# Startup modulation row sums moved from four PSUM banks to four 32-partition groups of one bank, with the row copies and transposes that follow

A Trainium2 kernel in raw Bass, reviewed for correctness before it was run.

## The reference

~~~python
import jax, jax.numpy as jnp
from jax import lax
import numpy as np
D_MODEL = 1024
BATCH = 1
SEQ = 128
DEPTH = 2
DEC_BATCH = 1
DEC_SEQ = 512
PAST_LEN = 128
GRID_W = 64
RET_HEADS = 4
RET_DK = 128
RET_DV = 256
RET_QK_W = RET_HEADS * RET_DK
RET_V_W = RET_HEADS * RET_DV
RET_CHUNK = 128
NA_HEADS = 8
NA_DH = 64
NA_W = NA_HEADS * NA_DH
NA_WIN_H = 8
NA_WIN_W = 16
Q_BLOCK = 128
D_FF = -(-8 * D_MODEL // (3 * 256)) * 256
ROPE_BASE = 10000.0
EPS = 1e-6
IN_WIDTHS = (RET_QK_W, RET_QK_W, RET_V_W, RET_V_W, NA_W, NA_W, NA_W)
IN_WIDTH = sum(IN_WIDTHS)
kernel_name = 'hybrid_retention_natten_diffusion_step'
def rmsnorm(x, g):
    xf = x.astype(jnp.float32)
    y = xf * lax.rsqrt(jnp.mean(xf * xf, axis=-1, keepdims=True) + EPS)
    return (y * g.astype(jnp.float32)).astype(x.dtype)
def adaln(cvec, w_ada, b_ada):
    return jnp.split(jax.nn.silu(cvec) @ w_ada + b_ada, 6, axis=-1)
def modulate(h, shift, scale):
    return h * (1 + scale[:, None, :]) + shift[:, None, :]
def project_in(hm, w_in):
    b, l = hm.shape[:2]
    points = [int(p) for p in np.cumsum(IN_WIDTHS)[:-1]]
    rq, rk, rv, rg, nq, nk, nv = jnp.split(hm @ w_in, points, axis=-1)
    return (rq.reshape(b, l, RET_HEADS, RET_DK), rk.reshape(b, l, RET_HEADS, RET_DK),
            rv.reshape(b, l, RET_HEADS, RET_DV), rg,
            nq.reshape(b, l, NA_HEADS, NA_DH), nk.reshape(b, l, NA_HEADS, NA_DH),
            nv.reshape(b, l, NA_HEADS, NA_DH))
def rope_2d(x):
    l = x.shape[1]
    t = jnp.arange(l)
    row = (t // GRID_W).astype(jnp.float32)
    col = (t % GRID_W).astype(jnp.float32)
    n_freq = x.shape[-1] // 4
    inv = ROPE_BASE ** (-jnp.arange(n_freq, dtype=jnp.float32) / n_freq)
    ang = jnp.concatenate([row[:, None] * inv, col[:, None] * inv], axis=-1)
    cos = jnp.cos(ang)[None, :, None, :]
    sin = jnp.sin(ang)[None, :, None, :]
    x1, x2 = jnp.split(x.astype(jnp.float32), 2, axis=-1)
    return jnp.concatenate([x1 * cos - x2 * sin, x1 * sin + x2 * cos], axis=-1).astype(x.dtype)
def retention_chunked(q, k, v, log_gamma, s0):
    b, l, h, dk = q.shape
    dv = v.shape[-1]
    n = l // RET_CHUNK
    pos = jnp.arange(RET_CHUNK, dtype=jnp.float32)
    rel = pos[:, None] - pos[None, :]
    decay_in = jnp.where(rel >= 0, jnp.exp(log_gamma[:, None, None] * jnp.maximum(rel, 0.0)), 0.0)
    xi = jnp.exp(log_gamma[:, None] * (pos + 1.0)).T[None, :, :, None]
    zeta = jnp.exp(log_gamma[:, None] * (RET_CHUNK - 1.0 - pos)).T[None, :, :, None]
    g_chunk = jnp.exp(log_gamma * RET_CHUNK)[None, :, None, None]
    def chunks(a):
        return jnp.moveaxis(a.reshape(b, n, RET_CHUNK, *a.shape[2:]), 1, 0)
    def step(s, inp):
        qc, kc, vc = inp
        scores = jnp.einsum('bnhd,bmhd->bhnm', qc, kc) * decay_in
        inner = jnp.einsum('bhnm,bmhe->bnhe', scores, vc)
        cross = jnp.einsum('bnhd,bhde->bnhe', qc, s) * xi
        s_new = g_chunk * s + jnp.einsum('bmhd,bmhe->bhde', kc * zeta, vc)
        return s_new, inner + cross
    s_fin, out = lax.scan(step, s0, (chunks(q), chunks(k), chunks(v)))
    return jnp.moveaxis(out, 0, 1).reshape(b, l, h, dv), s_fin
def retention_bidir(q, k, v, log_g, s0_f, s0_b):
    y_f, s_f = retention_chunked(q, k, v, log_g[0], s0_f)
    fl = lambda a: jnp.flip(a, axis=1)
    y_b, s_b = retention_chunked(fl(q), fl(k), fl(v), log_g[1], s0_b)
    return y_f + fl(y_b), s_f, s_b
def retention_output(y, gate, gn_gain):
    b, l = y.shape[:2]
    mu = jnp.mean(y, axis=-1, keepdims=True)
    var = jnp.mean(jnp.square(y - mu), axis=-1, keepdims=True)
    yn = ((y - mu) * lax.rsqrt(var + EPS)).reshape(b, l, RET_V_W) * gn_gain.astype(jnp.float32)
    return (jax.nn.silu(gate.astype(jnp.float32)) * yn).astype(gate.dtype)
def context_attention(q, k, v):
    b, lc, h, d = q.shape
    nb = lc // Q_BLOCK
    qb = jnp.moveaxis(q.reshape(b, nb, Q_BLOCK, h, d), 1, 0)
    def blk(qi):
        s = jnp.einsum('bqhd,bkhd->bhqk', qi, k).astype(jnp.float32)
        p = jax.nn.softmax(s, axis=-1).astype(v.dtype)
        return jnp.einsum('bhqk,bkhd->bqhd', p, v)
    o = lax.map(blk, qb)
    return jnp.moveaxis(o, 0, 1).reshape(b, lc, h * d)
def neighbourhood_attention(q, k, v, k_ctx, v_ctx, rpb):
    b, l, h, d = q.shape
    rows = l // GRID_W
    wh = min(NA_WIN_H, rows)
    ww = NA_WIN_W
    n_keys = wh * ww
    cols = jnp.arange(GRID_W)
    col_start = jnp.clip(cols - ww // 2, 0, GRID_W - ww)
    key_cols = col_start[:, None] + jnp.arange(ww)[None, :]
    col_off = key_cols - cols[:, None] + (NA_WIN_W - 1)
    q_rows = jnp.moveaxis(q.reshape(b, rows, GRID_W, h, d), 1, 0)
    def row_block(args):
        r, qr = args
        row_start = jnp.clip(r - wh // 2, 0, rows - wh)
        key_rows = row_start + jnp.arange(wh)
        idx = (key_rows[None, :, None] * GRID_W + key_cols[:, None, :]).reshape(GRID_W * n_keys)
        kw = jnp.take(k, idx, axis=1).reshape(b, GRID_W, n_keys, h, d)
        vw = jnp.take(v, idx, axis=1).reshape(b, GRID_W, n_keys, h, d)
        row_off = key_rows - r + (NA_WIN_H - 1)
        bias = rpb[:, row_off[:, None, None], col_off[None, :, :]]
        bias = jnp.transpose(bias, (0, 2, 1, 3)).reshape(h, GRID_W, n_keys).astype(jnp.float32)
        s_loc = jnp.einsum('bwhd,bwkhd->bhwk', qr, kw).astype(jnp.float32) + bias
        s_ctx = jnp.einsum('bwhd,bshd->bhws', qr, k_ctx).astype(jnp.float32)
        p = jax.nn.softmax(jnp.concatenate([s_loc, s_ctx], axis=-1), axis=-1).astype(v.dtype)
        return (jnp.einsum('bhwk,bwkhd->bwhd', p[..., :n_keys], vw)
                + jnp.einsum('bhws,bshd->bwhd', p[..., n_keys:], v_ctx))
    o = lax.map(row_block, (jnp.arange(rows), q_rows))
    return jnp.moveaxis(o, 0, 1).reshape(b, l, h * d)
def swiglu(h, wg, wu, wd):
    return (jax.nn.silu(h @ wg) * (h @ wu)) @ wd
def block_tail(x, hm, y_ret, y_na, g1, sh2, sc2, g2, w_ret_out, w_na_out, w_gate, w_o,
               n_post_mix, n_pre_ffn, n_post_ffn, w_ffn_gate, w_ffn_up, w_ffn_down):
    g_ret, g_na = jnp.split(jax.nn.sigmoid(hm @ w_gate), 2, axis=-1)
    mixed = (g_ret * (y_ret @ w_ret_out) + g_na * (y_na @ w_na_out)) @ w_o
    x = x + g1[:, None, :] * rmsnorm(mixed, n_post_mix)
    hf = modulate(rmsnorm(x, n_pre_ffn), sh2, sc2)
    return x + g2[:, None, :] * rmsnorm(swiglu(hf, w_ffn_gate, w_ffn_up, w_ffn_down), n_post_ffn)
def setup_inputs(seed: int = 0) -> dict:
    key = jax.random.key(seed)
    ks = jax.random.split(key, 24)
    f32 = jnp.float32
    nrm = lambda k, shape, s: jax.random.normal(k, shape, f32) * s
    gamma0 = 1.0 - 2.0 ** (-5.0 - np.arange(RET_HEADS, dtype=np.float32))
    logit0 = jnp.asarray(np.log(gamma0 / (1.0 - gamma0)), f32)
    return {
        'x_prompt': nrm(ks[0], (BATCH, SEQ, D_MODEL), 1.0),
        'x_sample': nrm(ks[1], (DEC_BATCH, DEC_SEQ, D_MODEL), 1.0),
        'cache_na_k': nrm(ks[2], (DEC_BATCH, DEPTH, PAST_LEN, NA_HEADS, NA_DH), 1.0),
        'cache_na_v': nrm(ks[3], (DEC_BATCH, DEPTH, PAST_LEN, NA_HEADS, NA_DH), 1.0),
        'state_ret': nrm(ks[4], (DEC_BATCH, DEPTH, 2, RET_HEADS, RET_DK, RET_DV), 0.5),
        'c': nrm(ks[5], (DEC_BATCH, D_MODEL), 1.0),
        'c_ctx': nrm(ks[6], (D_MODEL,), 1.0),
        'w_ada': nrm(ks[7], (DEPTH, D_MODEL, 6 * D_MODEL), 0.5 * D_MODEL ** -0.5),
        'b_ada': nrm(ks[8], (DEPTH, 6 * D_MODEL), 0.01),
        'norm_pre_mix': 1.0 + nrm(ks[9], (DEPTH, D_MODEL), 0.05),
        'norm_post_mix': 1.0 + nrm(ks[10], (DEPTH, D_MODEL), 0.05),
        'norm_pre_ffn': 1.0 + nrm(ks[11], (DEPTH, D_MODEL), 0.05),
        'norm_post_ffn': 1.0 + nrm(ks[12], (DEPTH, D_MODEL), 0.05),
        'w_in': nrm(ks[13], (DEPTH, D_MODEL, IN_WIDTH), D_MODEL ** -0.5),
        'ret_decay_logit': logit0[None, None, :] + nrm(ks[14], (DEPTH, 2, RET_HEADS), 0.1),
        'ret_gn_gain': 1.0 + nrm(ks[15], (DEPTH, RET_V_W), 0.05),
        'na_rpb': nrm(ks[16], (DEPTH, NA_HEADS, 2 * NA_WIN_H - 1, 2 * NA_WIN_W - 1), 0.02),
        'w_ret_out': nrm(ks[17], (DEPTH, RET_V_W, D_MODEL), RET_V_W ** -0.5),
        'w_na_out': nrm(ks[18], (DEPTH, NA_W, D_MODEL), NA_W ** -0.5),
        'w_gate': nrm(ks[19], (DEPTH, D_MODEL, 2 * D_MODEL), D_MODEL ** -0.5),
        'w_o': nrm(ks[20], (DEPTH, D_MODEL, D_MODEL), D_MODEL ** -0.5),
        'w_ffn_gate': nrm(ks[21], (DEPTH, D_MODEL, D_FF), D_MODEL ** -0.5),
        'w_ffn_up': nrm(ks[22], (DEPTH, D_MODEL, D_FF), D_MODEL ** -0.5),
        'w_ffn_down': nrm(ks[23], (DEPTH, D_FF, D_MODEL), D_FF ** -0.5),
    }
def reference(x_prompt, x_sample, cache_na_k, cache_na_v, state_ret, c, c_ctx, w_ada, b_ada,
              norm_pre_mix, norm_post_mix, norm_pre_ffn, norm_post_ffn, w_in, ret_decay_logit,
              ret_gn_gain, na_rpb, w_ret_out, w_na_out, w_gate, w_o, w_ffn_gate, w_ffn_up,
              w_ffn_down):
    f32 = jnp.float32
    q_scale = NA_DH ** -0.5
    k_scale = RET_DK ** -0.5
    x = x_prompt
    b_p = x.shape[0]
    k_list, v_list, s_list = [], [], []
    for l in range(DEPTH):
        sh1, sc1, g1, sh2, sc2, g2 = adaln(c_ctx[None, :], w_ada[l], b_ada[l])
        hm = modulate(rmsnorm(x, norm_pre_mix[l]), sh1, sc1)
        rq, rk, rv, rg, nq, nk, nv = project_in(hm, w_in[l])
        log_g = jax.nn.log_sigmoid(ret_decay_logit[l].astype(f32))
        s0 = jnp.zeros((b_p, RET_HEADS, RET_DK, RET_DV), f32)
        y, s_f, s_b = retention_bidir(rq.astype(f32), rk.astype(f32) * k_scale, rv.astype(f32),
                                      log_g, s0, s0)
        y_ret = retention_output(y, rg, ret_gn_gain[l])
        y_na = context_attention(nq * q_scale, nk, nv)
        x = block_tail(x, hm, y_ret, y_na, g1, sh2, sc2, g2, w_ret_out[l], w_na_out[l], w_gate[l],
                       w_o[l], norm_post_mix[l], norm_pre_ffn[l], norm_post_ffn[l],
                       w_ffn_gate[l], w_ffn_up[l], w_ffn_down[l])
        k_list.append(nk)
        v_list.append(nv)
        s_list.append(jnp.stack([s_f, s_b], axis=1).astype(x_prompt.dtype))
    y_prompt = x
    new_cache_na_k = jnp.stack(k_list, axis=1)
    new_cache_na_v = jnp.stack(v_list, axis=1)
    new_state_ret = jnp.stack(s_list, axis=1)
    x = x_sample
    for l in range(DEPTH):
        sh1, sc1, g1, sh2, sc2, g2 = adaln(c, w_ada[l], b_ada[l])
        hm = modulate(rmsnorm(x, norm_pre_mix[l]), sh1, sc1)
        rq, rk, rv, rg, nq, nk, nv = project_in(hm, w_in[l])
        rq = rope_2d(rq)
        rk = rope_2d(rk)
        log_g = jax.nn.log_sigmoid(ret_decay_logit[l].astype(f32))
        y, _, _ = retention_bidir(rq.astype(f32), rk.astype(f32) * k_scale, rv.astype(f32), log_g,
                                  state_ret[:, l, 0].astype(f32), state_ret[:, l, 1].astype(f32))
        y_ret = retention_output(y, rg, ret_gn_gain[l])
        y_na = neighbourhood_attention(nq * q_scale, nk, nv, cache_na_k[:, l], cache_na_v[:, l],
                                       na_rpb[l])
        x = block_tail(x, hm, y_ret, y_na, g1, sh2, sc2, g2, w_ret_out[l], w_na_out[l], w_gate[l],
                       w_o[l], norm_post_mix[l], norm_pre_ffn[l], norm_post_ffn[l],
                       w_ffn_gate[l], w_ffn_up[l], w_ffn_down[l])
    y_sample = x
    return (y_prompt, y_sample, new_cache_na_k, new_cache_na_v, new_state_ret)
_drawn_inputs = setup_inputs
def setup_inputs(seed=0):
    import zlib
    import numpy as np
    out = dict(_drawn_inputs(seed))
    spreads = {}
    factors = {'norm_post_ffn': 2.787, 'na_rpb': 45.981}
    for name, (base, spread) in spreads.items():
        noise = np.random.default_rng([zlib.crc32(name.encode()), seed]).standard_normal(out[name].shape)
        drawn = base * np.exp(spread * noise) if base else spread * noise
        out[name] = __import__('jax').numpy.asarray(drawn.astype(out[name].dtype))
    for name, factor in factors.items():
        out[name] = (out[name] * factor).astype(out[name].dtype)
    return out
~~~

## The kernel before

This version passed the check below.

Parts that the change does not touch are left out, as marked.

~~~python
from contextlib import ExitStack
import numpy as np
import concourse.bass as bass
from concourse import mybir
P = 128
D = 1024
KD = D // P
NS, NP_ = 512, 128
T = NS + NP_
HALF = T // 2
DEPTH = 2
RH, DV = 4, 256
NPAIR = 4
GW, GR = 64, 8
WIN = 16
DFF = 2816
FB = DFF // 256
ADA = 6 * KD
SLAB = 1024
RING, MORE = 4, 4
AHEAD = 3
TILES = T // P
CUT = 3 * P
PER_LAYER = 138
SLABS = DEPTH * PER_LAYER
WIDE, W_O, LAST = 58, 64, 130
ADA_RING = 4
EPS = 1e-6
K_SCALE = P ** -0.5
Q_SCALE = 64 ** -0.5
BIG = 1e30
# ... lines 32 to 34 left out
ACT = mybir.ActivationFunctionType
ALU = mybir.AluOpType
N_PRE_MIX, N_POST_MIX, N_PRE_FFN, N_POST_FFN, GN, B_ADA = (KD * i for i in range(6))
NPAR = 11 * KD
SH1, SC1, G1, SH2, SC2, G2 = (KD * i for i in range(6))
ADA_ORDER = [a + c for c in range(KD) for a in (SC1, SH1)] + [a + c for a in (G1, SC2, SH2, G2) for c in range(KD)]
BLOCKS = [(0, 2, 0), (0, 3, 1), (1, 3, 1), (2, 2, 2)]
KIND_W = [256, 384, 256]
KIND_AT = [0, 384, 896]
STRIP_AT = [128, 0, 0]
BIASW = 1280
PLACE = [{0: 1, 1: 2, "ctx": 0}, {0: 1, 1: 2, 2: 3, "ctx": 0}, {2: 1, 3: 2, 1: 3, "ctx": 0}, {2: 1, 3: 2, "ctx": 0}]
STEPS = NPAIR * 10
DIAG, CTX_DIAG = 384, 896
ORDER = (4, 0, 1, 2, 3)
RELW = 2 * NS
# ... lines 51 to 57 left out
class Units(Tally):
# ... lines 59 to 63 left out
    def take(self):
        self.eng.wait_ge(self.free[self.count % 2], self.count // 2)
        return self.tile()
# ... lines 67 to 69 left out
    def get(self):
        self.eng.wait_ge(self.ready, self.count + 1)
        return self.tile()
# ... lines 73 to 77 left out
def build(nc, x_in, w_main, w_first, w_ada, params, decay, state_in, ctx_k, ctx_v, biases, ccol, cvec,
# ... lines 79 to 81 left out
    with ctx:
        arena0 = -(-nc.sbuf_base // 32) * 32
        room = nc.sbuf_usable_end - arena0
        nc.alloc_sbuf_tensor("arena", [P, (room - 64) // 4], F32)
# ... lines 86 to 93 left out
        def sem(name):
            return ctx.enter_context(nc.semaphore(name))
# ... lines 96 to 105 left out
        zpos = fixed("zpos", [P, 2])
        ident = fixed("ident", [P, P])
        par = fixed("par", [P, DEPTH, NPAR])
        NL = DEPTH * 2 * RH
# ... lines 110 to 112 left out
        zh = fixed("zh", [P, 2])
        mod = fixed("mod", [P, DEPTH, 6 * KD, 2])
        am1 = fixed("am1", [P, DEPTH, KD, 2])
        am2 = fixed("am2", [P, DEPTH, KD, 2])
        gm1 = fixed("gm1", [P, DEPTH, KD, 2])
        gm2 = fixed("gm2", [P, DEPTH, KD, 2])
        epsc = fixed("epsc", [P, 1])
        cc = fixed("cc", [P, KD, 2])
        flag = fixed("flag", [P, 1])
        flag_a = fixed("flag_a", [P, 1])
# ... lines 123 to 126 left out
        Z = top[0]
# ... lines 128 to 136 left out
        B = KD * T * 4
# ... lines 138 to 166 left out
        nva = n0.p
        nv = n0("nv", [P, 5, NPAIR, 4, 64], F32R)
        HI, LO = (0, 3), (1, 2)
        gate_at = n0.p - Z
        nqk = [[n0(f"{n}{i}", [P, T], F32R) for n in ("nqh", "nql", "nkh", "nkl")] for i in range(2)]
        gate4 = Map(gate_at)("gate4", [P, 4, T])
        ckh = n0("ckh", [P, NPAIR, P], F32R); ckl = n0("ckl", [P, NPAIR, P], F32R)
        cv_ = n0("cv_", [P, NPAIR, 4, 64], F32R)
        cvh, cvl = cv_[:, :, 0::3, :], cv_[:, :, 1:3, :]
        pch = n0("pch", [P, P], F32R); pcl = n0("pcl", [P, P], F32R)
        nkst = n0("nkst", [P, 2, P])
        bias = [n0(f"bias{i}", [P, BIASW]) for i in range(2)]
        s_at = n0.p - Z
        s = n0("s", [P, 2, NS])
        c0 = Map(s_at)
        ckr = c0("ckr", [P, NPAIR, P]); cvr = c0("cvr", [P, NS])
        ada_at = ((room - Z) // 32) * 32 - (ADA_RING + 1) * D * 4
        assert n0.p - Z <= ada_at
        n1 = Map(ada_at)
        pth = n1("pth", [P, 2, 2, NS], F32R); ptl = n1("ptl", [P, 2, 2, NS], F32R)
        nvst = Map(n1.p - Z)("nvst", [P, NS])
        avs = n1("avs", [P, T])
        a0 = Map(ada_at)
        ada = [a0(f"ada{i}", [P, D]) for i in range(ADA_RING)]
        junk = a0("junk", [P, D])
        g0 = Map(ada_at)
        gains = g0("gains", [P, 2, D])
        xs = [g0(f"xs{i}", [P, D]) for i in range(2)]
        zs = g0("zs", [P, KD, P])
        t0 = Map(0)
        t1 = [t0(f"t1_{i}", [P, D]) for i in range(2)]
        u0 = Map(2 * B)
        xu = u0("xu", [P, TILES, D])
        xt = at("xt", [P, KD, T], Z)
        wf = [at(f"first{k}", [P, 2 * D], k * 2 * D * 4) if k < 5 else u0(f"first{k}", [P, 2 * D]) for k in range(KD)]
        mrows = u0("mrows", [P, 2 * D])
        m1 = Map(B)
        m1.p = nva
        ynh = m1("ynh", [P, NPAIR, T], F32R); ynl = m1("ynl", [P, NPAIR, T], F32R)
        m1.p += 4 * T * 4
        mtmp = m1("mtmp", [P, T])
        mh, ml = hmh, hml
        e0 = Map(m1.p - Z)
        for s_ in range(RING, RING + MORE):
            raw_at = e0.p - Z
            wl.append(e0(f"wl{s_}", [P, SLAB], F32R))
            raw.append(Map(raw_at)(f"raw{s_}", [P, SLAB]))
            wh.append(e0(f"wh{s_}", [P, SLAB], F32R))
        assert e0.p - Z <= ada_at
        f0 = Map(2 * B)
        hidh = f0("hidh", [P, 2, 2, T], F32R); hidl = f0("hidl", [P, 2, 2, T], F32R)
        sig = f0("sig", [P, T])
        assert f0.p <= m1.p
        unit = [ctx.enter_context(nc.psum_tensor(f"unit{i}", [P, 2, 512], F32)) for i in range(2)]
        sc = [ctx.enter_context(nc.psum_tensor(f"sc{i}", [P, 512], F32)) for i in range(2)]
        tp = [ctx.enter_context(nc.psum_tensor(f"tp{i}", [P, 512], F32)) for i in range(2)]
        def sems(names):
            return [sem(n) for n in names.split()]
        w_in, w_hi, w_lo = ([sem(f"{n}{i}") for i in range(RING + MORE)] for n in ("w_in", "w_hi", "w_lo"))
        first_in = [sem(f"first_in{k}") for k in range(KD)]
        cc_ready, sums_ready, rows_1, rows_2, turned = sems("cc_ready sums_ready rows_1 rows_2 turned")
        early_in, csb_in, zv_ready = sems("early_in csb_in zv_ready")
        ada_more = [sem(f"ada_more{i}") for i in range(ADA_RING)]
        unit_ready = sem("unit_ready")
        unit_free = [sem(f"unit_free{i}") for i in range(2)]
        unit_hi, const_in, cv_load, const_set, ada_done, cs_ready, mod_ready = sems("unit_hi const_in cv_load const_set ada_done cs_ready mod_ready")
        ss_ready, rt_ready, rr_ready, xn_ready, xs_ready = sems("ss_ready rt_ready rr_ready xn_ready xs_ready")
        tr_ready, tr_free, hmh_ready, hm_ready, z_ready, zh_ready, hm0_ready = sems("tr_ready tr_free hmh_ready hm_ready z_ready zh_ready hm0_ready")
        wo_done, gm_ready, rows_out, gains_in = sems("wo_done gm_ready rows_out gains_in")
        yv_ready, ysd_ready, yn_scaled, x_saved, x_back = sems("yv_ready ysd_ready yn_scaled x_saved x_back")
        lg_e, lg_z, dst_ready, dexp_ready, swap_ready, roped, qk_hi, qk_ready = sems("lg_e lg_z dst_ready dexp_ready swap_ready roped qk_hi qk_ready")
# ... lines 238 to 253 left out
        def halves(ap):
            return ap.rearrange("p (a b) -> p a b", a=2)
        def flat(ap):
            return ap.rearrange("p a b -> p (a b)")
        def heads_of(ap, pairs=2):
# ... lines 259 to 263 left out
        STREAMS = ((0, slice(0, NS)), (1, slice(NS, T)))
        EARLY, CONSTS = 16 * 4, 16 * 3
# ... lines 266 to 269 left out
        LIN_AT = [[3, 5, 7, 10]] * (NPAIR - 1) + [[3, 6, 9, 12]]
# ... lines 271 to 289 left out
        def _(pe):
            U = Units(pe, unit, unit_ready, unit_free)
# ... lines 292 to 333 left out
            def turn_tile():
                i = tiles.count
                pe.wait_ge(xs_ready, i + 1)
                if i >= 2:
                    pe.wait_ge(tr_free, i - 1)
                if by_two(i - 2):
                    pe.wait_ge(zv_ready, halves_of(i - 2))
                of = xu[:, i, :] if i < TILES else xs[i % 2][:, :]
                for c in range(KD):
                    mm = pe.transpose(banks(i)[c // 4][:, c % 4 * P:(c % 4 + 1) * P], of[:, c * P:(c + 1) * P], ident[:, :])
                mm.then_inc(tr_ready, 1)
                tiles.add()
            def first_columns(norm):
                units = []
                for n in range(2):
                    w, _, _ = slab(P)
                    u = U.take()
                    units.append((u, w))
                    U.add()
                    for k in range(KD):
                        if n == 0 and k % 4 == 0:
                            pe.wait_ge(hm_ready, norm * 2 * TILES + 5 + k // 4)
                        if n == 0 and k == 4:
                            turn_tile()
                        product(u[:, 0, 0:CUT], w(k), [t[:, k, 0:CUT] for t in (hmh, hml)], k == 0, k == KD - 1)
                turn_tile()
                for n, (u, w) in enumerate(units):
                    for k in range(KD):
                        if n == 0 and k % 4 == 0:
                            pe.wait_ge(hm_ready, (norm + 1) * 2 * TILES - 1 + k // 4)
                        mm = product(u[:, 1, 0:T - CUT], w(k), [t[:, k, CUT:T] for t in (hmh, hml)], k == 0, k == KD - 1)
                    mm.then_inc(unit_ready, 1)
                    slab_done.append((unit_ready, U.count - 1 + n))
            pe.wait_ge(const_set, 1)
            pe.wait_ge(cc_ready, 1)
            for k in range(KD):
                pe.wait_ge(first_in[k], 16)
                for n in range(4):
                    mm = pe.matmul(unit[n // 2][0:2, n % 2, :], cc[:, k, :], wf[k][:, n * 512:(n + 1) * 512],
                                   start=k == 0, stop=k == KD - 1)
                if k == 4:
                    pe.wait_ge(early_in, EARLY)
                for _ in range((0, 0, 0, 0, 2, 2, 1, 0)[k]):
                    turn_tile()
            mm.then_inc(sums_ready, 1)
            for half, done in enumerate((rows_1, rows_2)):
                pe.wait_ge(done, 1)
                for c in range(KD * half, KD * half + KD):
                    mm = pe.transpose(unit[0][:, 0, 2 * c:2 * c + 2], mrows[0:2, c * P:(c + 1) * P], ident[0:2, 0:2])
            mm.then_inc(turned, 1)
            def two_columns():
                units = []
                for _ in range(2):
                    w, _, _ = slab(P)
                    units.append((U.take(), w))
                    U.add()
                for k in range(KD):
                    pe.wait_ge(hm0_ready, k + 1)
                    for u, w in units:
                        for h in range(2):
                            mm = product(u[:, h, 0:HALF], w(k), [t[:, k, h * HALF:(h + 1) * HALF] for t in (hmh, hml)], k == 0, k == KD - 1)
                        if k == KD - 1:
                            mm.then_inc(unit_ready, 1)
                for n in range(2):
                    slab_done.append((unit_ready, U.count - 1 + n))
            for l in range(DEPTH):
                def turn_head():
                    pe.wait_ge(yn_scaled, heads.count)
                    pe.wait_ge(p_full, heads.count * 5)
                    u = U.take()
                    for t in range(TILES):
                        for c in range(2):
                            out = u[:, c, t * P:(t + 1) * P] if t < 4 else sc[0][:, c * P:(c + 1) * P]
                            mm = pe.transpose(out, y[:, t, c * P:(c + 1) * P], ident[:, :])
                    U.give(mm)
                for h in range(RH):
                    if h == 0:
                        if l:
                            first_columns(2 * l - 1)
                        else:
                            two_columns()
                    else:
                        column()
                        column()
                        turn_head()
                    values()
                    pe.wait_ge(qk_ready, heads.count * 2 + 2)
                    pe.transpose(tp[0][:, 0:P], ks[:, NS:T], ident[:, :]).then_inc(kt_ready, 1)
                    def score(n):
                        i = ORDER[n]
# ... lines 424 to 449 left out
                    for t in range(4):
                        out = u[:, t // 2, t % 2 * DV:(t % 2 + 1) * DV]
                        for i in range(4):
                            if t == 0:
                                pe.wait_ge(p_ready, heads.count * 5 + i + 2)
                            at_ = slice(i * NS + t * P, i * NS + (t + 1) * P)
                            product(out, (ph[:, at_], pl[:, at_]), (vh[:, i, :], vl[:, i, :]), i == 0, False)
                        for d in range(2):
                            at_ = slice(t * P, (t + 1) * P)
                            mm = product(out, (qdh[:, d, at_], qdl[:, d, at_]), (s0h[:, d, :], s0l[:, d, :]), False, d == 1)
                    U.give(mm)
# ... lines 461 to 477 left out
                lin, av = U.tile(), U.tile(1)
# ... lines 479 to 493 left out
                def score(g):
# ... lines 495 to 500 left out
                    nqh, nql, nkh, nkl = nqk[p % 2]
                    rows = slice(64 * hh, 64 * hh + 64)
                    if j < 4:
                        first, tiles, _ = BLOCKS[j]
                        n = tiles * P
                        q = [t[rows, j * P:(j + 1) * P] for t in (nqh, nql)]
                        product(sc[g % 2][:, 0:n], q, [t[rows, first * P:first * P + n] for t in (nkh, nkl)], True, True)
                        mm = product(sc[g % 2][:, n:n + P], q, [t[rows, p, :] for t in (ckh, ckl)], True, True)
                    else:
                        mm = product(sc[g % 2][:, 0:P], [t[rows, NS:T] for t in (nqh, nql)],
                                     [t[rows, NS:T] for t in (nkh, nkl)], True, True)
                    mm.then_inc(nsc_ready, 1)
                def turn(g):
# ... lines 514 to 518 left out
                    for i, t in enumerate(tiles):
                        to = PLACE[j][t] if j < 4 else 0
                        mm = pe.transpose(tp[g % 2][:, to * P:(to + 1) * P], s[:, g % 2, i * P:(i + 1) * P], ident[:, :])
                    mm.then_inc(t_ready, 1)
                def weigh(head, group):
# ... lines 524 to 530 left out
                    else:
# ... lines 532 to 536 left out
                        for i in range(2):
                            at_ = slice((i + 1) * P, (i + 2) * P)
                            parts.append((vals(group * 2 + i), both, pth[:, group, :, at_], ptl[:, group, :, at_]))
                    for i, (val, out, hi, lo) in enumerate(parts):
# ... lines 541 to 584 left out
                def mixer_part(u, t, ks):
                    cols = slice(t * P, (t + 1) * P)
                    for k in ks:
                        if k == len(parts):
# ... lines 589 to 591 left out
                        for h in range(2):
                            ns = slice(h * 512, h * 512 + 512)
                            mm = product(u[:, h, :], (mh[:, k, cols], ml[:, k, cols]), (hi[:, 0, ns], lo[:, 0, ns]),
                                         k == 0, k == KD - 1)
# ... lines 596 to 657 left out
        def _(sp):
            def weights(i):
# ... lines 660 to 667 left out
                sp.dma_start(raw[slot[i]][:, :], w_main[i]).then_inc(w_in[slot[i]], 16)
            sp.dma_start(cc[:, :, :], ccol).then_inc(cv_load, 16)
            for k in range(KD):
                if k == KD - 1:
                    for i in range(2):
                        weights(i)
                sp.dma_start(wf[k][:, :], w_first[k]).then_inc(first_in[k], 16)
            for i in range(2, SLABS):
                weights(i)
        @block.gpsimd
        def _(g):
            g.memset(epsc[:, :], EPS).then_inc(const_set, 1)
            g.dma_start(x[:, :, :], x_in).then_inc(x_back, 16)
            for to, of in ((lt[:, 5, :], decay), (ident[:, :], ident_in), (par[:, :, :], params), (zpos[:, :], zpos_in)):
                g.dma_start(to, of).then_inc(early_in, 16)
            for to, of in ((rel[:, :], rel_in), (pos[:, :, :], pos_in), (rope[:, :, :], rope_in)):
# ... lines 684 to 760 left out
        def _(act):
            U = Units(act, unit, unit_ready, unit_free)
# ... lines 763 to 781 left out
                if i > TILES:
                    act.wait_ge(hm_ready, 2 * (i - TILES) - 1)
                for c in range(4 if by_two(i) else KD):
                    if c == 4:
                        act.wait_ge(hm_ready, 2 * (i - TILES))
                    a = act.activation(zs[:, c, :], banks(i)[c // 4][:, c % 4 * P:(c % 4 + 1) * P], ACT.Identity,
                                       scale=scale[:, c, n:n + 1], bias=shift[:, c, n:n + 1])
                a.then_inc(tr_free, 1)
                act.wait_ge(tr_free, i + 1)
                act.activation(hmh[:, 0:4, t * P:(t + 1) * P], zs[:, 0:4, :], ACT.Copy).then_inc(hmh_ready, 1)
                if by_two(i):
                    act.wait_ge(zv_ready, halves_of(i))
                act.activation(hmh[:, 4:8, t * P:(t + 1) * P], zs[:, 4:8, :], ACT.Copy).then_inc(hmh_ready, 1)
                tiles.add()
            def head_root():
                act.wait_ge(yv_ready, heads.count)
                act.activation(y_sd[:, :], y_mv[:, :, 1], ACT.Sqrt, bias=epsc[:, 0:1]).then_inc(ysd_ready, 1)
            act.wait_ge(cv_load, 16)
            act.activation(cc[:, :, :], cc[:, :, :], ACT.Silu).then_inc(cc_ready, 1)
            act.wait_ge(const_set, 1)
            act.wait_ge(lg_z, 1)
            act.activation(lt[:, 0, :], lt[:, 1, :], ACT.Exp, scale=-1.0).then_inc(lg_e, 1)
            act.wait_ge(x_back, 16)
            for t in range(TILES):
                root(x[:, t, :], xu[:, t, :], ss2, rt2, t)
            for t in range(TILES):
                if t == TILES - 1:
                    split(2)
                act.wait_ge(tr_ready, t + 1)
                for c in range(2):
                    a = act.activation(xt[:, c * 4:c * 4 + 4, t * P:(t + 1) * P],
                                       banks(t)[c][:, :].rearrange("p (c n) -> p c n", c=4), ACT.Copy)
                a.then_inc(tr_free, 1)
                tiles.add()
            act.wait_ge(sums_ready, 1)
            act.activation(mrows[0:2, 0:D], flat(unit[0][0:2, :, :]), ACT.Copy).then_inc(rows_1, 1)
            for c in range(KD):
                act.wait_ge(z_ready, c + 1)
                act.activation(hmh[:, c, :], xt[:, c, :], ACT.Copy).then_inc(zh_ready, 1)
            split(2)
            act.wait_ge(const_in, CONSTS)
            for l in range(DEPTH):
                for h in range(RH):
                    act.wait_ge(dst_ready, heads.count + 1)
                    if heads.count:
                        act.wait_ge(p_full, heads.count * 5)
                    act.activation(dst[:, :], dst[:, :], ACT.Exp)
                    at_f, at_b = (l * 2 * RH + d * RH + h for d in range(2))
                    for d, a_ in enumerate((at_f, at_b)):
                        act.activation(xf[:, d, :], pos[:, d, :], ACT.Exp, scale=lg[:, a_:a_ + 1])
                    for d, a_ in enumerate((at_f, at_b)):
                        a = act.activation(zh[:, d:d + 1], zpos[:, d:d + 1], ACT.Exp, scale=lg[:, a_:a_ + 1])
                    a.then_inc(dexp_ready, 1)
                    if h:
                        head_root()
                    for n, (to, sw, scale) in enumerate(((qs, qsw, 1.0), (ks, ksw, K_SCALE))):
                        u = U.get()
                        for of, part in whole(u, to[:, :], l and h == 0):
                            a = act.activation(part, of, ACT.Copy, scale=scale)
                        U.release(a)
                        if l or h or n:
                            split()
                        act.drain()
                        act.activation(sw[0:64, :], to[64:P, 0:NS], ACT.Copy)
                        act.activation(sw[64:P, :], to[0:64, 0:NS], ACT.Copy).then_inc(swap_ready, 1)
                        if h and n:
                            U.add()
                    for n, (to, of) in enumerate(((qh, qs), (kh, ks))):
                        act.wait_ge(roped, heads.count * 2 + n + 1)
                        act.activation(to[:, :], of[:, :], ACT.Copy).then_inc(qk_hi, 1)
                    act.wait_ge(qd_full, heads.count + 1)
# ... lines 853 to 931 left out
                for n in range(2):
                    ps = slice(n * 2, n * 2 + 2)
                    u = U.get()
                    for a in range(2):
# ... lines 936 to 954 left out
                lin, av = U.tile(), U.tile(1)
# ... lines 956 to 966 left out
                for g in range(STEPS + 3):
# ... lines 968 to 977 left out
                    if g % 5 == 2 and g > 5:
                        head = g // 5 - 1
                        to, of = (slice(64 * (i % 2), 64 * (i % 2) + 64) for i in (head, head + 1))
                        act.wait_ge(pt_done, (l * 2 * NPAIR + head + 1) * 3)
                        if head == 0:
                            act.wait_ge(nv_saved, (l + 1) * 16)
                        act.activation(avs[to, :], flat(av[:, :, :])[of, 0:T], ACT.Copy).then_inc(av_half, 1)
                    if v == 8 or v == 3 and 10 < g < STEPS:
                        split()
# ... lines 987 to 1016 left out
                for t in range(TILES + 1):
# ... lines 1018 to 1023 left out
                    if t >= 1:
                        modulated(t - 1, am2[:, l], mod[:, l, SH2:SH2 + KD])
                    if t < TILES:
                        act.wait_ge(xn_ready, 2 * l * TILES + t + 1)
# ... lines 1028 to 1049 left out
                for t in range(TILES + 1):
# ... lines 1051 to 1056 left out
                    if l == 0 and t >= 1:
                        modulated(t - 1, am1[:, 1], mod[:, 1, SH1:SH1 + KD])
                    if l == 0 and t < TILES:
                        act.wait_ge(xn_ready, TILES + t + 1)
# ... lines 1061 to 1064 left out
        def _(dve):
            U = Units(dve, unit, unit_ready, unit_free)
# ... lines 1067 to 1105 left out
            def modulated(t, scale, shift):
                i = tiles_z.count
                n = 1 if t == TILES - 1 else 0
                if by_two(TILES + i):
# ... lines 1110 to 1116 left out
                    dve.wait_ge(zv_ready, halves_of(TILES + i))
                for half in (slice(0, 4), slice(4, 8)):
                    lows.add()
                    dve.wait_ge(hmh_ready, lows.count)
# ... lines 1121 to 1147 left out
            def modulation(n):
                for _ in range(n):
# ... lines 1150 to 1153 left out
                    for which in range(2):
                        dve.drain()
                        a = dve.tensor_tensor_reduce(junk[:, :], ada[i % ADA_RING][:, :], csb[:, which, :], 1.0,
                                                     par[:, l, B_ADA + chunk:B_ADA + chunk + 1], ALU.mult, ALU.add,
                                                     mod[:, l, chunk, which:which + 1])
                    a.then_inc(ada_done, 1)
                    adas.add()
            def scales(l, parts):
                dve.drain()
                for out, part, gain, plus in parts:
                    a = dve.scalar_tensor_tensor(out=out[:, l], in0=mod[:, l, part:part + KD, :], scalar=plus,
                                                 in1=par[:, l, gain:gain + KD].unsqueeze(2).broadcast_to([P, KD, 2]),
                                                 op0=ALU.add, op1=ALU.mult)
# ... lines 1167 to 1173 left out
            def head_stats():
                U.wait_released(2)
                U.wait_released(1)
                for t in range(TILES):
                    dve.bn_stats(y_stats[:, t, :], y[:, t, :])
                dve.drain()
                for t in range(TILES):
                    a = dve.bn_aggr(y_mv[:, t, :], y_stats[:, t, :])
                a.then_inc(yv_ready, 1)
            def head_scaled():
                dve.wait_ge(ysd_ready, heads.count)
                dve.reciprocal(y_rs[:, :], y_sd[:, :])
                dve.drain()
                for t in range(TILES):
                    a = dve.tensor_scalar(y[:, t, :], y[:, t, :], y_mv[:, t, 0:1], y_rs[:, t:t + 1], ALU.subtract, ALU.mult)
                a.then_inc(yn_scaled, 1)
            def head_norm(h):
                u = U.get()
                if h == 0 and layer.count:
                    dve.wait_ge(x_saved, layer.count * 16)
                gain = [par[:, layer.count, GN + h * 2 + c:GN + h * 2 + c + 1] for c in range(2)]
                for c in range(2):
                    a = dve.scalar_tensor_tensor(out=yret[:, h * 2 + c, 0:NS], in0=u[:, c, :], scalar=gain[c],
                                                 in1=sg[:, c, 0:NS], op0=ALU.mult, op1=ALU.mult)
                U.release(a)
                for c in range(2):
                    a = dve.scalar_tensor_tensor(out=yret[:, h * 2 + c, NS:T], in0=sc[0][:, c * P:(c + 1) * P], scalar=gain[c],
                                                 in1=sg[:, c, NS:T], op0=ALU.mult, op1=ALU.mult)
                a.then_inc(yret_ready, 1)
            dve.wait_ge(early_in, EARLY)
            decays()
            for t in range(TILES):
                scaled(t)
            split(2)
            dve.wait_ge(sums_ready, 1)
            dve.tensor_copy(mrows[0:2, D:2 * D], flat(unit[1][0:2, :, :])).then_inc(rows_2, 1)
            dve.wait_ge(turned, 1)
            dve.tensor_tensor(mod[:, 0, 0:2 * KD, :], unit[0][:, 0, 0:4 * KD].rearrange("p (c n) -> p c n", n=2),
                              par[:, 0, B_ADA:B_ADA + 2 * KD].unsqueeze(2).broadcast_to([P, 2 * KD, 2]), ALU.add)
            scales_mix(0)
            dve.wait_ge(tr_free, TILES)
            for c in range(KD + 1):
                if c < KD:
                    for i, cols in STREAMS:
                        a = dve.tensor_scalar(xt[:, c, cols], xt[:, c, cols], am1[:, 0, c, i:i + 1], mod[:, 0, SH1 + c, i:i + 1],
                                              ALU.mult, ALU.add)
                    a.then_inc(z_ready, 1)
                if c >= 1:
                    dve.wait_ge(zh_ready, c)
                    lo(hml[:, c - 1, :], xt[:, c - 1, :], hmh[:, c - 1, :]).then_inc(hm0_ready, 1)
            split(2)
            dve.wait_ge(const_in, CONSTS)
            for l in range(DEPTH):
                for h in range(RH):
                    at_f, at_b = (l * 2 * RH + d * RH + h for d in range(2))
                    dve.tensor_scalar(dst[:, :], rel[:, :], nlg[:, at_b:at_b + 1], None, ALU.mult)
                    dve.drain()
                    dve.scalar_tensor_tensor(out=dst[:, :], in0=rel[:, :], scalar=lg[:, at_f:at_f + 1], in1=dst[:, :],
                                             op0=ALU.mult, op1=ALU.min).then_inc(dst_ready, 1)
                    if h:
                        head_stats()
                    dve.wait_ge(dexp_ready, heads.count + 1)
                    for at_ in (DIAG, CTX_DIAG):
                        dve.tensor_tensor(dst[:, at_:at_ + P], dst[:, at_:at_ + P], ident[:, :], ALU.add)
                    if h:
                        head_scaled()
                    for n, (a, b) in enumerate(((qs, qsw), (ks, ksw))):
                        U.add()
                        if l or h or n:
                            split()
                        if h and n:
                            head_norm(h - 1)
                        dve.wait_ge(swap_ready, heads.count * 2 + n + 1)
# ... lines 1247 to 1330 left out
                for n in range(2):
                    ps = slice(n * 2, n * 2 + 2)
                    wait_hi()
                    u = U.get()
# ... lines 1335 to 1348 left out
                lin, av = U.tile(), U.tile(1)
# ... lines 1350 to 1357 left out
                for g in range(STEPS + 3):
# ... lines 1359 to 1378 left out
                    if g % 5 == 2 and g > 5:
                        of = g // 5 - 1
                        rows = slice(64 * (of % 2), 64 * (of % 2) + 64)
                        dve.wait_ge(av_half, l * 2 * NPAIR + of + 1)
                        dve.tensor_tensor(yna[rows, of // 2, :], flat(av[:, :, :])[rows, 0:T], avs[rows, :], ALU.add).then_inc(av_free, 1)
                    if v == 8 or v == 3 and 10 < g < STEPS:
                        split()
# ... lines 1386 to 1424 left out
                for t in range(TILES + 1):
                    if t == TILES - 1:
                        split(3)
                    if t < TILES:
                        u = U.get()
                        dve.wait_ge(gains_in, (2 * l + 1) * 16)
                        U.release(residual(flat(u[:, :, :]), t1[t % 2][:, :], t))
                        dve.wait_ge(x_back, (l + 2) * 16)
                        add_residual(t1[t % 2][:, :], t)
                    if t >= 1:
                        modulated(t - 1, am2[:, l], mod[:, l, SH2:SH2 + KD])
                    if t < TILES:
                        scaled(t)
# ... lines 1438 to 1454 left out
                for b in range(1, FB - 1):
# ... lines 1456 to 1458 left out
                    for t in range(TILES):
                        u = U.get()
                        if b == 1:
                            U.release(dve.tensor_copy(mix[:, t, :], flat(u[:, :, :])))
                        else:
                            U.release(dve.tensor_tensor(mix[:, t, :], flat(u[:, :, :]), mix[:, t, :], ALU.add))
                        if t in (1, 3):
                            split()
# ... lines 1467 to 1471 left out
                for t in range(TILES + 1):
                    if t < TILES:
                        u = U.get()
                        U.release(dve.tensor_tensor(mix[:, t, :], flat(u[:, :, :]), mix[:, t, :], ALU.add))
                        dve.drain()
                        dve.tensor_tensor(csb[:, t % 2, :], mix[:, t, :], gains[:, 1 if t == TILES - 1 else 0, :], ALU.mult)
# ... lines 1478 to 1480 left out
                    if l == 0 and t >= 1:
                        modulated(t - 1, am1[:, 1], mod[:, 1, SH1:SH1 + KD])
                    if l == 0 and t < TILES:
                        scaled(t)
# ... lines 1485 to 1487 left out
def slabs_of(w, cols, rows=KD):
    K, N = w.shape
    return w.reshape(K // P // rows, rows, P, N // cols, cols).transpose(3, 0, 2, 1, 4).reshape(-1, P, rows * cols)
def feature_major(v):
    return np.swapaxes(v.reshape(*v.shape[:-1], KD, P), -1, -2)
def main_slabs(w_in, w_gate, w_ret_out, w_na_out, w_o, w_fg, w_fu, w_fd):
    q, k, v, g, nq, nk, nv = np.split(w_in, np.cumsum([512, 512, 1024, 1024, 512, 512]), axis=1)
    parts = []
    for h in range(RH):
        a, b = slice(h * P, (h + 1) * P), slice(h * DV, (h + 1) * DV)
        parts += [slabs_of(q[:, a], P), slabs_of(k[:, a], P), slabs_of(v[:, b], 256, 4), slabs_of(g[:, b], P)]
    for j in range(2):
        c = slice(j * 512, (j + 1) * 512)
        parts += [slabs_of(w_gate[:, :D][:, c], P), slabs_of(w_ret_out[:, c], P)]
    for p in range(NPAIR):
        c = slice(p * P, (p + 1) * P)
        parts += [slabs_of(nq[:, c], P), slabs_of(nk[:, c], P)]
        if p == 0:
            parts.append(slabs_of(nv, 256, 4))
    for J in range(2):
        c = slice(J * 512, (J + 1) * 512)
        parts += [slabs_of(w_gate[:, D:][:, c], P), slabs_of(w_na_out[:, c], 256, 4)]
    parts.append(slabs_of(w_o, D, 1))
# ... lines 1511 to 1517 left out
def window_biases(rpb):
# ... lines 1519 to 1523 left out
    out = np.zeros((rpb.shape[0] * NPAIR * 2, P, BIASW), np.float32)
    for kind, (b, u0) in enumerate(((0, 16), (1, 0), (3, 0))):
        n = KIND_W[kind]
        c = 16 * b + np.arange(16)[:, None, None, None]
        key = 16 * b - 16 + u0 + np.arange(n // GR)[None, None, :, None]
        start = np.clip(c - WIN // 2, 0, GW - WIN)
        inside = np.broadcast_to((key >= start) & (key < start + WIN), (16, GR, n // GR, GR)).reshape(P, n)
        out[:, :, KIND_AT[kind]:KIND_AT[kind] + n] = np.where(inside, strips[:, :, STRIP_AT[kind]:STRIP_AT[kind] + n], -BIG)
    return out
def constants():
# ... lines 1534 to 1542 left out
    zpos = np.concatenate([P - 1 - p, p], 1).astype(np.float32)
    return dict(rope=rope, rel=rel, pos=pos, zpos=zpos, ident=np.eye(P, dtype=np.float32))
def kernel(**inputs):
    import concourse.bacc as bacc
# ... lines 1547 to 1570 left out
    for name in list(arrays):
        arrays[name] = np.ascontiguousarray(arrays[name])
        args.append(nc.dram_tensor(name, arrays[name].shape, mybir.dt.from_np(arrays[name].dtype), kind="ExternalInput").ap())
    args += [nc.dram_tensor(name, shape, F32, kind="ExternalOutput").ap() for name, shape in outs.items()]
    args.append(nc.dram_tensor("x_keep", (P, TILES, D), F32, kind="Internal").ap())
    args.append(nc.dram_tensor("g_rows", (DEPTH, 2, 2, D), F32, kind="Internal").ap())
# ... lines 1577 to 1585 left out
~~~

## The change

The first adaLN rows (2048 columns, two conditioning vectors) come from 32 small fp32 matmuls with only two stationary columns, so most of the PE array is idle. The change gives each 512-column piece its own column group by writing it to partitions `32 * n` of a single bank, so that the four pieces of one `k` can overlap. ACT and DVE then copy two pieces each to the same partitions of a smaller `mrows`. The transposes read each piece from its own row group and write to `unit[1]`, away from the bank still being copied.

~~~diff
--- before.py
+++ after.py
@@ -198,9 +198,9 @@
         u0 = Map(2 * B)
         xu = u0("xu", [P, TILES, D])
         xt = at("xt", [P, KD, T], Z)
         wf = [at(f"first{k}", [P, 2 * D], k * 2 * D * 4) if k < 5 else u0(f"first{k}", [P, 2 * D]) for k in range(KD)]
-        mrows = u0("mrows", [P, 2 * D])
+        mrows = u0("mrows", [P, 512])
         m1 = Map(B)
         m1.p = nva
         ynh = m1("ynh", [P, NPAIR, T], F32R); ynl = m1("ynl", [P, NPAIR, T], F32R)
         m1.p += 4 * T * 4
@@ -368,9 +368,9 @@
             pe.wait_ge(cc_ready, 1)
             for k in range(KD):
                 pe.wait_ge(first_in[k], 16)
                 for n in range(4):
-                    mm = pe.matmul(unit[n // 2][0:2, n % 2, :], cc[:, k, :], wf[k][:, n * 512:(n + 1) * 512],
+                    mm = pe.matmul(unit[0][32 * n:32 * n + 2, 0, :], cc[:, k, :], wf[k][:, n * 512:(n + 1) * 512],
                                    start=k == 0, stop=k == KD - 1)
                 if k == 4:
                     pe.wait_ge(early_in, EARLY)
                 for _ in range((0, 0, 0, 0, 2, 2, 1, 0)[k]):
@@ -378,9 +378,10 @@
             mm.then_inc(sums_ready, 1)
             for half, done in enumerate((rows_1, rows_2)):
                 pe.wait_ge(done, 1)
                 for c in range(KD * half, KD * half + KD):
-                    mm = pe.transpose(unit[0][:, 0, 2 * c:2 * c + 2], mrows[0:2, c * P:(c + 1) * P], ident[0:2, 0:2])
+                    rows = slice(c // 4 * 32, c // 4 * 32 + 2)
+                    mm = pe.transpose(unit[1][:, 0, 2 * c:2 * c + 2], mrows[rows, c % 4 * P:(c % 4 + 1) * P], ident[rows, rows])
             mm.then_inc(turned, 1)
             def two_columns():
                 units = []
                 for _ in range(2):
@@ -813,9 +814,11 @@
                                        banks(t)[c][:, :].rearrange("p (c n) -> p c n", c=4), ACT.Copy)
                 a.then_inc(tr_free, 1)
                 tiles.add()
             act.wait_ge(sums_ready, 1)
-            act.activation(mrows[0:2, 0:D], flat(unit[0][0:2, :, :]), ACT.Copy).then_inc(rows_1, 1)
+            for n in range(2):
+                a = act.activation(mrows[32 * n:32 * n + 2, :], unit[0][32 * n:32 * n + 2, 0, :], ACT.Copy)
+            a.then_inc(rows_1, 1)
             for c in range(KD):
                 act.wait_ge(z_ready, c + 1)
                 act.activation(hmh[:, c, :], xt[:, c, :], ACT.Copy).then_inc(zh_ready, 1)
             split(2)
@@ -1205,11 +1208,13 @@
             for t in range(TILES):
                 scaled(t)
             split(2)
             dve.wait_ge(sums_ready, 1)
-            dve.tensor_copy(mrows[0:2, D:2 * D], flat(unit[1][0:2, :, :])).then_inc(rows_2, 1)
+            for n in range(2, 4):
+                a = dve.tensor_copy(mrows[32 * n:32 * n + 2, :], unit[0][32 * n:32 * n + 2, 0, :])
+            a.then_inc(rows_2, 1)
             dve.wait_ge(turned, 1)
-            dve.tensor_tensor(mod[:, 0, 0:2 * KD, :], unit[0][:, 0, 0:4 * KD].rearrange("p (c n) -> p c n", n=2),
+            dve.tensor_tensor(mod[:, 0, 0:2 * KD, :], unit[1][:, 0, 0:4 * KD].rearrange("p (c n) -> p c n", n=2),
                               par[:, 0, B_ADA:B_ADA + 2 * KD].unsqueeze(2).broadcast_to([P, 2 * KD, 2]), ALU.add)
             scales_mix(0)
             dve.wait_ge(tr_free, TILES)
             for c in range(KD + 1):
~~~

## The check

The check is the build for the chip, then a run in the instruction-level simulator with its race detector on. The run must end, and the outputs must be finite and agree with the reference within bounds. The ways it can end:

A. it passes
B. a data race: two accesses to the same memory (SBUF, PSUM or DRAM) that nothing orders, a PSUM bank conflict among them
C. a semaphore race: a wait that different increments can meet, or an increment or clear that is not ordered with a wait and can change what the wait sees
D. deadlock or hang: instructions wait on each other for ever, whether the build finds the cycle, the simulator stops, or the run times out
E. NaN or inf turns up in an output or on the way
F. wrong values: finite, but they differ from the reference by more than the check allows
G. a read of memory that was never written or still holds another tile's data, or an access out of bounds
H. the build refuses the kernel: no space, an operand or instruction that the hardware rules do not allow, or a check of the builder such as low-precision accumulation
I. the chip stops the program with an error

## The review, before the run

**Index mapping.** Column chunk `c` of 2048 lies in piece `c // 4`, at offset `c % 4 * P`. The transpose reads `mrows[rows, c % 4 * P:...]` with `rows` starting at `c // 4 * 32`. Chunks 0–3, 4–7, 8–11 and 12–15 therefore read partitions 0, 32, 64 and 96, which is correct. `ident[rows, rows]` is a 2×2 identity on the same partitions as the data. The output columns `2c:2c+2` fill 0..31, and DVE reads exactly `0:4 * KD` = 32 of them. Nothing unwritten is read.

**Accumulation groups.** Four groups are open at once in `unit[0]` bank 0, each with `start=k == 0`. The Trainium skill's PSUM page limits what a starting matmul clears to the bank and the quadrants it writes. With M = 2 that is one quadrant each, so n = 1 does not clear the bits of n = 0. Safe if the simulator follows that rule.

**ACT and DVE on one bank.** Both wait only for `sums_ready`, then read `unit[0][.., 0, :]` with no order between them. ACT takes quadrants 0 and 1, and DVE takes 2 and 3. The same page reports different quadrants of one bank as clean. A detector that goes by whole banks would object, so some risk stays here.

**PE against the copies.** After `rows_1` the transposes write `unit[1]` bank 0 while DVE may still read `unit[0]`. The banks differ, so this is safe. The second half waits for `rows_2`, which covers mrows partitions 64 and 96.

**Counts.** `rows_1`, `rows_2`, `turned` and `sums_ready` each get one increment and are waited for at 1. Putting the increment on the second of two in-order copies is the pattern the kernel already uses, as in `a.then_inc(tr_free, 1)`.

**Reuse of the units.** `two_columns` writes both units only after `hm0_ready`. DVE raises that after its `mod` read of `unit[1]`. PE has also passed `rows_1` and `rows_2`, so the reads of `unit[0]` are done. The interleaved `turn_tile` banks cannot be unit banks, since the old version held all four of them during the sums.

**SBUF.** `mrows` shrinks from 8 KiB to 2 KiB per partition at the same place, after `xu` (20 KiB) and three `wf` tiles. It is a subset of the old range, so there is no new overlap. `ident` is loaded by then through `early_in`.

**Numerics.** The fp32 products and the order of the k sum are unchanged.

**Row tiles into one bank.** Transposes c = 3 and c = 4 use row groups 0 and 32, run back to back, and write all quadrants of one bank. The PSUM page says different row tiles must not write one bank × quadrant together. Only address-disjoint writes from one in-order engine are involved, so the simulator probably accepts it. On silicon it would be doubtful.

**Partition 96: the least trusted place.** For n = 3 the output is `unit[0][96:98, 0, :]`. For c ≥ 12 both transpose operands start at partition 96. No call states a tile position, so the builder must derive (0, 96) and (96, 0) from the start partitions. The PE slices visible in the old version start at 0 or 64 (`slice(64 * hh, 64 * hh + 64)`), so no line shown proves that 96 is accepted. The TensorE page lists 96 as a legal position and measures a 4×4 packing. It also quotes quadrant 3 as "not supported" in the XBUS table, and its column-only packing stops at three tiles. A builder that derives positions only for 0, 32 and 64 would refuse this kernel before any simulation. No line closes this doubt, while the data flow is otherwise clean.

Chances: A 37%, B 14%, C 1%, D 1%, E 1%, F 4%, G 2%, H 38%, I 2%.

Forecast: H

## The result

The version failed with a data race.

~~~text
PsumBankConflict: PSUM bank conflict (core 0): PE WRITE(unit1) and the earlier PE WRITE(unit1) both use PSUM bank 2, partitions 0-31, and nothing orders them: the earlier instruction is PE instruction #76 and engine PE is only synchronized with PE instructions through #72. PSUM collision: two Tensor Engine matmuls from different row tiles (stationary operands at SBUF partitions 0 and 32, tiling mode 32x128) write the same PSUM bank quadrant (partitions 0-127 and 0-127) without ordering. The PE array runs different row tiles of one tiling mode concurrently; on trn2 this is NRT error 1004 (PSUM_COLLISION) at 4 or more fp32 columns per matmul and silently wrong sums at 1-2 columns. Order the two with a semaphore wait, or put them on different banks. (neuron-cc's scheduler fences such pairs, in a pass concourse does not run; Tile serializes the accesses to each PSUM bank.)
Prior Instruction I-293 :  PE Matmult out=[dt.float32@unit1_set+6:[[1024, 128], [1, 2]]] in=[dt.float32@ident_68_set:[[128, 2], [1, 2]], dt.float32@mrows_176_set+384:[[512, 2], [1, 128]]] start_tensor_calc=True stop_tensor_calc=True is_transpose=True tile_size=(32, 128) tile_position=(0, 0) 
Current Instruction I-294 :  PE Matmult out=[dt.float32@unit1_set+8:[[1024, 128], [1, 2]]] in=[dt.float32@ident_68_set+4128:[[128, 2], [1, 2]], dt.float32@mrows_176_set+16384:[[512, 2], [1, 128]]] start_tensor_calc=True stop_tensor_calc=True is_transpose=True tile_size=(32, 128) tile_position=(32, 0) 
~~~

## The repair

A later version passed the same check. Against the failing version:

~~~diff
--- before.py
+++ after.py
@@ -374,19 +374,19 @@
                 if k == 4:
                     pe.wait_ge(early_in, EARLY)
                 for _ in range((0, 0, 0, 0, 2, 2, 1, 0)[k]):
                     turn_tile()
             mm.then_inc(sums_ready, 1)
             for half, done in enumerate((rows_1, rows_2)):
                 pe.wait_ge(done, 1)
                 for c in range(KD * half, KD * half + KD):
                     rows = slice(c // 4 * 32, c // 4 * 32 + 2)
-                    mm = pe.transpose(unit[1][:, 0, 2 * c:2 * c + 2], mrows[rows, c % 4 * P:(c % 4 + 1) * P], ident[rows, rows])
+                    mm = pe.transpose(unit[1 - half][:, c // 4 % 2, c % 4 * 2:c % 4 * 2 + 2], mrows[rows, c % 4 * P:(c % 4 + 1) * P], ident[rows, rows])
             mm.then_inc(turned, 1)
             def two_columns():
                 units = []
                 for _ in range(2):
                     w, _, _ = slab(P)
                     units.append((U.take(), w))
                     U.add()
                 for k in range(KD):
                     pe.wait_ge(hm0_ready, k + 1)
@@ -1207,20 +1207,22 @@
             decays()
             for t in range(TILES):
                 scaled(t)
             split(2)
             dve.wait_ge(sums_ready, 1)
             for n in range(2, 4):
                 a = dve.tensor_copy(mrows[32 * n:32 * n + 2, :], unit[0][32 * n:32 * n + 2, 0, :])
             a.then_inc(rows_2, 1)
             dve.wait_ge(turned, 1)
-            dve.tensor_tensor(mod[:, 0, 0:2 * KD, :], unit[1][:, 0, 0:4 * KD].rearrange("p (c n) -> p c n", n=2),
-                              par[:, 0, B_ADA:B_ADA + 2 * KD].unsqueeze(2).broadcast_to([P, 2 * KD, 2]), ALU.add)
+            for half in range(2):
+                of = slice(half * KD, half * KD + KD)
+                dve.tensor_tensor(mod[:, 0, of, :].rearrange("p (a c) n -> p a (c n)", a=2), unit[1 - half][:, :, 0:KD],
+                                  par[:, 0, B_ADA + half * KD:B_ADA + half * KD + KD].rearrange("p (a c) -> p a c", a=2).unsqueeze(3).broadcast_to([P, 2, 4, 2]), ALU.add)
             scales_mix(0)
             dve.wait_ge(tr_free, TILES)
             for c in range(KD + 1):
                 if c < KD:
                     for i, cols in STREAMS:
                         a = dve.tensor_scalar(xt[:, c, cols], xt[:, c, cols], am1[:, 0, c, i:i + 1], mod[:, 0, SH1 + c, i:i + 1],
                                               ALU.mult, ALU.add)
                     a.then_inc(z_ready, 1)
                 if c >= 1:
~~~

## Which parts matter

Each of these was run through the same check:

- only the part of the repair at lines 383 to 383 (from `mm = pe.transpose(unit[1][:, 0, 2 * c:2 * c + 2], mrows[rows, c % 4 * `) of the failing version: read memory that it had not written, or went out of bounds ("RuntimeError: Attempt to read data for psum tensor unit1 (id: 2) accessed memory that's partially uninitialized")
- only the part of the repair at lines 1216 to 1217 (from `dve.tensor_tensor(mod[:, 0, 0:2 * KD, :], unit[1][:, 0, 0:4 * KD].rear`) of the failing version: failed with a data race, as before

## Why

**The fault.** The change moved each 512-column piece of the sums to its own 32 partitions of `mrows`. The transposes then took their operands from there: `rows = slice(c // 4 * 32, c // 4 * 32 + 2)`, with `mrows[rows, ...]` and `ident[rows, rows]`. The start partition of the operands fixes the row tile of the PE array. So c = 0–3 run on row tile 0, c = 4–7 on row tile 32, c = 8–11 on 64 and c = 12–15 on 96. All sixteen still write one place, `unit[1][:, 0, 2 * c:2 * c + 2]`: one bank, over all 128 partitions.

Before the change each of these sixteen transposes read `mrows[0:2, ...]` and `ident[0:2, 0:2]`. They all used one row tile, so sharing a bank was harmless.

**How the message comes about.** The prior instruction writes at `unit1_set+6` and reads `mrows_176_set+384`. That is c = 3, since 2·3 = 6 and 3·128 = 384. The current one writes at `+8` and reads `+16384` = 32·512, which is c = 4. Their tile positions are printed as (0, 0) and (32, 0).

The numbers agree. Before these transposes PE issues 8·4 = 32 sum matmuls and 5 turned tiles of 8 transposes, 72 instructions in all. c = 0 to 3 are then #73 to #76. PE waited for `rows_1`, which ACT raises after `sums_ready`, and that covers PE only through #72. Nothing PE waits for between c = 3 and c = 4 covers #76. The columns 6–7 and 8–9 are disjoint, but the rule goes by bank and quadrant.

The steps from c = 7 to 8 and from 11 to 12 have the same form. The wait for `rows_2` does not help at 7 to 8, because DVE raises it after `sums_ready`, not after any transpose. The run stopped at the first pair, so these two were not reported.

**The repair.** The new output is `unit[1 - half][:, c // 4 % 2, c % 4 * 2:c % 4 * 2 + 2]`. Row tile 0 goes to bank 0 of `unit[1]`, row tile 32 to its bank 1, row tile 64 to bank 0 of `unit[0]` and row tile 96 to its bank 1. Among these transposes, each bank now receives writes from one row tile only, so the conflict is gone rather than hidden. The second half may write over `unit[0]` because PE has by then waited for `rows_1` and `rows_2`, so both readers of the sums are done.

The DVE lines remove no race. They follow the new layout, reading columns 0 to 7 of both banks of each unit.

The part runs decide this. With line 383 alone the race no longer stops the run. Instead the old DVE read of `unit[1][:, 0, 0:4 * KD]` covers 32 columns of a bank in which only columns 0–7 are written, and it stops as partially uninitialised. With the DVE lines alone the transposes are unchanged and the race remains.

The rest of the change stays as it was in the passing version: the sums at `unit[0][32 * n:32 * n + 2, 0, :]`, the split copies and the smaller `mrows`. They are not faulty in themselves, though placing the pieces on different partitions is what gave the transposes different row tiles.

Another cure would keep the single bank and make PE wait on a semaphore raised by the last transpose of each group of four. The message allows it; not run.

## On a chip

It can do harm on a chip: the Trainium skill's PSUM page reports that two TensorE writes from different row tiles into one bank and quadrant raise error 1004 at 4 or more fp32 columns and give silently wrong sums at 1–2, and the tool message says the same. These transposes write 2 columns each, so the likely harm is wrong modulation values with no error. Whether this particular pair overlaps in time on silicon is not shown.

## The review in hindsight

The review found the exact place and then let it go. It named c = 3 and c = 4, their row groups 0 and 32, the shared bank and the page's rule. Then it wrote: "Only address-disjoint writes from one in-order engine are involved, so the simulator probably accepts it." Both halves of that excuse were unchecked. The rule goes by bank and quadrant, so disjoint columns do not help. It is also a rule about one engine's own row tiles, so program order on PE is no defence. What the code lacked was a wait between the two transposes, or a second bank in `unit[1][:, 0, ...]`. With that followed through, the letter was B, which received 14%.

The forecast went to partition 96 instead. The page the review itself cited lists 96 as a legal position, and the repaired version still uses 96 and passes.

Other readings of it held: the source side of the index mapping, the zero regions of four groups in one bank, and the ACT and DVE reads in different quadrants all stay in the version that passed.

## What to carry to other kernels

When operands of small matmuls or transposes move to other 32-partition groups, work out the row tile of each from its start partition, then list which bank and quadrants each writes. Where different row tiles of one tiling mode write the same bank and quadrant, put them on different banks or put a semaphore wait or an explicit drain between them; disjoint columns and program order on PE are not enough. Different column tiles writing different quadrants of one bank passed here. When outputs move to other banks, move the reader with them, or it may read columns that nothing has written, as the first part run here did.
